# A change to a kernel

A Trainium2 kernel in raw Bass. Each change is traced through the code before it is run; then its result is given, and at the end why.

## The inputs

From the reference program:

~~~python
D_MODEL = 1024
BATCH = 1
SEQ = 1024
DEPTH = 2
DEC_BATCH = 8
DEC_SEQ = 4
PAST_LEN = 2048
PAGE_SIZE = 128
N_A_LAYERS = DEPTH // 2
N_B_LAYERS = DEPTH - N_A_LAYERS
SSM_GROUP = 16
SSM_GROUPS = D_MODEL // SSM_GROUP
SSM_STATE = 64
DT_MIN = 1e-3
DT_MAX = 1e-1
HEAD_DIM = 64
HEADS_PER_BRANCH = D_MODEL // HEAD_DIM
KV_HEADS_PER_BRANCH = 4
Q_PER_KV = HEADS_PER_BRANCH // KV_HEADS_PER_BRANCH
BRANCHES = ((128, 1), (512, 4), (2048, 16))
N_BRANCH = len(BRANCHES)
Q_WIDTH = N_BRANCH * HEADS_PER_BRANCH * HEAD_DIM
KV_WIDTH = N_BRANCH * 2 * KV_HEADS_PER_BRANCH * HEAD_DIM
ATTN_OUT = HEADS_PER_BRANCH * HEAD_DIM
D_FF = 4 * D_MODEL
ROPE_THETA = 10000.0
NORM_EPS = 1e-6
MAX_Q_BLOCK = 128
kernel_name = "yoco_s5_dilated_swa_decode_step"
~~~

The reference program's inputs, by name, type and shape:

~~~text
x_prompt: float32 [1, 1024, 1024]
x_sample: float32 [8, 4, 1024]
cache_kv_w128: float32 [8, 128, 2, 4, 64]
cache_kv_w512: float32 [8, 512, 2, 4, 64]
cache_kv_w2048: float32 [8, 2048, 2, 4, 64]
state_ssm_re: float32 [1, 8, 64, 64]
state_ssm_im: float32 [1, 8, 64, 64]
norm_mix: float32 [2, 1024]
norm_ffn: float32 [2, 1024]
ssm_a_re: float32 [1, 64, 64]
ssm_a_im: float32 [1, 64, 64]
ssm_log_dt: float32 [1, 64]
ssm_b_re: float32 [1, 64, 64, 16]
ssm_b_im: float32 [1, 64, 64, 16]
ssm_c_re: float32 [1, 64, 16, 64]
ssm_c_im: float32 [1, 64, 16, 64]
ssm_d: float32 [1, 1024]
w_glu: float32 [1, 1024, 2048]
kv_norm: float32 [1024]
w_kv: float32 [1024, 1536]
w_q: float32 [1, 1024, 3072]
w_o: float32 [1, 1024, 1024]
w_up: float32 [2, 1024, 4096]
w_down: float32 [2, 4096, 1024]
final_norm: float32 [1024]
~~~

## The kernel

This version passes the check below. Parts that the changes do not touch are left out, as marked.

~~~python
import concourse.bass as bass
from concourse import mybir
from contextlib import ExitStack
F32 = mybir.dt.float32
F32R = mybir.dt.float32r
ACT = mybir.ActivationFunctionType
ALU = mybir.AluOpType
AX = mybir.AxisListType
D = 1024
SEQ = 1024
NS, TS = 8, 4
NSMP = NS * TS
NT = SEQ + NSMP
KT = D // 128
TG, TW = 3, NT // 3
G, PST, GC = 64, 64, 16
NQ = G // 2
L = 8
NCH = SEQ // L
UC = NCH + NS
# ... lines 21 to 28 left out
RS_AT = H_AT + KT * NT * 4
TMP_AT = RS_AT + NT * 4
SMALL_AT = TMP_AT + 2 * NT * 4
XH_AT = SMALL_AT + 4096
XL_AT = XH_AT + KT * NT * 4
HIDH_AT = XL_AT + KT * NT * 4
# ... lines 35 to 44 left out
class Chain:
    def __init__(self, eng, sem, n=0):
        self.eng, self.sem, self.n = eng, sem, n
    def __call__(self, ins):
        self.n += 1
        ins.then_inc(self.sem, 1)
        self.eng.wait_ge(self.sem, self.n)
# ... lines 52 to 56 left out
class Mem:
# ... lines 58 to 61 left out
        self.ps = ctx.enter_context(nc.psum_tensor("PS", [128, 8, 512], F32))
        self.h = self.at("H", [128, KT, NT], F32, H_AT)
        self.rs = self.at("RS", [128, NT], F32, RS_AT)
        self.tmp = self.at("TMP", [128, 2, NT], F32, TMP_AT)
# ... lines 66 to 69 left out
        self.xh = self.at("XH", [128, KT, NT], F32R, XH_AT)
        self.xl = self.at("XL", [128, KT, NT], F32R, XL_AT)
# ... lines 72 to 76 left out
    def at(self, name, shape, dt, offset):
        return self.nc.alloc_sbuf_tensor_at(name, shape, dt, offset=self.base + offset)
    def dram(self, name, shape):
        return self.nc.dram_tensor(name, shape, F32).ap()
class Ahead:
    def __init__(self, nc, m, sig, loads, gain=None):
# ... lines 83 to 86 left out
        for slot, dst, src in self.loads:
            sp.dma_start(dst, src).then_inc(self.w_in[slot], 16)
    def hi(self, act):
        for s in range(2):
            act.wait_ge(self.w_in[s], self.per_slot)
            raw, wh = self.m.raw[:, s, :], self.m.wh[:, s, :]
            if self.gain is None:
                self.nc.scalar.activation(wh, raw, ACT.Copy).then_inc(self.w_hi, 1)
                continue
            for k in range(KT):
                c = slice(256 * k, 256 * k + 256)
                ins = self.nc.scalar.activation(wh[:, c], raw[:, c], ACT.Copy, scale=self.m.gain[:, self.gain, k:k + 1])
            ins.then_inc(self.w_hi, 1)
    def lo(self, dve):
        for s in range(2):
            dve.wait_ge(self.w_hi, s + 1)
            raw, wh, wl = self.m.raw[:, s, :], self.m.wh[:, s, :], self.m.wl[:, s, :]
            if self.gain is None:
                self.nc.vector.tensor_tensor(wl, raw, f32(wh), ALU.subtract).then_inc(self.w_lo, 1)
                continue
            for k in range(KT):
                c = slice(256 * k, 256 * k + 256)
                ins = self.nc.vector.scalar_tensor_tensor(out=wl[:, c], in0=raw[:, c], scalar=self.m.gain[:, self.gain, k:k + 1],
                                                          in1=f32(wh[:, c]), op0=ALU.mult, op1=ALU.subtract)
            ins.then_inc(self.w_lo, 1)
G_MIX0, G_MIX1, G_FFN0, G_FFN1, G_KV, G_FIN, G_SKIP = range(7)
def f32(ap):
    return ap.bitcast(F32)
def load_phase(nc, m, a):
    with ExitStack() as ctx:
        sig = Signals(m, "load")
# ... lines 118 to 121 left out
        block = ctx.enter_context(nc.Block())
# ... lines 123 to 125 left out
        def _(sp):
            xp = a["x_prompt"][0].rearrange("(t p) d -> p t d", p=128)
            sp.dma_start(m.ident[:], a["c_ident"]).then_inc(c_in, 16)
            for i in range(2):
                sp.dma_start(xt[:, 4 * i:4 * i + 4, :], xp[:, 4 * i:4 * i + 4, :]).then_inc(x_in[i], 16)
            sp.dma_start(xt[0:NSMP, 8, :], a["x_sample"].rearrange("n t d -> (n t) d")).then_inc(x_in[2], 16)
        @block.scalar
        def _(act):
            for i, (name, n) in enumerate((("norm_mix", 16), ("norm_ffn", 16))):
                act.dma_start(rows[16 * i:16 * i + 16, :], a[name].rearrange("l (k p) -> (l k) p", p=128)).then_inc(c_in, 16)
            act.dma_start(rows[32:40, :], a["kv_norm"].rearrange("(k p) -> k p", p=128)).then_inc(c_in, 16)
            act.dma_start(rows[40:48, :], a["final_norm"].rearrange("(k p) -> k p", p=128)).then_inc(c_in, 16)
            act.dma_start(rows[48:56, :], a["ssm_d"].rearrange("l (k p) -> (l k) p", p=128)).then_inc(c_in, 16)
            for u in range(1, 18, 2):
                t, half = u // 2, u % 2
                act.wait_ge(turned, u + 1)
                n = nrow(t)
                nc.scalar.activation(m.h[:, 4 * half:4 * half + 4, 128 * t:128 * t + n],
                                     m.ps[:, u % 8, :].rearrange("p (k c) -> p k c", k=4)[:, :, 0:n],
                                     ACT.Copy).then_inc(kept_odd, 1)
# ... lines 146 to 176 left out
def norm_steps(nc, m, ahead=None):
    if m.norm_signals is None:
        sig = Signals(m, "norm")
        m.norm_signals = [sig(n) for n in ("squared", "sq_hi", "sq_lo", "summed", "mean", "root", "rs_step")]
    squared, sq_hi, sq_lo, summed, mean, root, rs_step = m.norm_signals
    now = m.norms
    at = KT * now
# ... lines 184 to 220 left out
        step = Chain(dve, rs_step, 4 * now)
# ... lines 222 to 228 left out
        sig = Signals(m, "split")
        m.split_signals = [sig(n) for n in ("scaled", "x_hi", "x_lo")]
    scaled, x_hi, x_lo = m.split_signals
    at = KT * m.splits
# ... lines 233 to 262 left out
def product(nc, m, bank, wh, wl, xh, xl, kn, sem, ready=None):
# ... lines 264 to 279 left out
def mlp_phase(nc, m, phase, gain, w_up, w_down):
# ... lines 281 to 283 left out
    with ExitStack() as ctx:
        sig = Signals(m, phase)
        ahead = Ahead(nc, m, sig, [(j, m.raw[:, j, :].rearrange("p (k n) -> p k n", k=KT),
# ... lines 287 to 290 left out
        block = ctx.enter_context(nc.Block())
        USED = (2, 4, 8, 12)
        def load(sp, c, j):
            raw = m.raw[:, j % 2, :]
            if j < 2:
                src = up_v[:, :, bass.ds(c * 512 + 256 * j, 256)]
                dst = raw.rearrange("p (k n) -> p k n", k=KT)
            else:
                src = down_v[:, bass.ds(c * 4, 4), 512 * (j - 2):512 * (j - 1)]
# ... lines 300 to 302 left out
        def _(sp):
            ahead.load(sp)
            def body(c):
                for j in range(4):
                    if isinstance(c, int) and c == NC_ - 1 and j >= 2:
                        continue
                    sp.wait_ge(w_lo, 4 * c + j + 1)
                    load(sp, c + (j + 2) // 4, (j + 2) % 4)
            peeled(sp, NC_, body)
# ... lines 312 to 405 left out
def mix_blocks(w, b, gated):
    wv = w.rearrange("(k p) n -> p k n", p=128)
# ... lines 408 to 411 left out
    sig = Signals(m, phase)
# ... lines 413 to 415 left out
def mix_product_phase(nc, m, phase, w, gated, ahead):
    NB = KT if gated else KT // 2
    with ExitStack() as ctx:
        sig = Signals(m, phase)
# ... lines 420 to 424 left out
        block = ctx.enter_context(nc.Block())
# ... lines 426 to 429 left out
        def last(c):
# ... lines 431 to 438 left out
        def _(sp):
            def body(c):
                for s in range(2):
                    if not last(c):
                        sp.wait_ge(w_lo, 2 * c + s + 1)
                        load(sp, 2 * c + s + 2, s)
            loop(sp, body)
        @block.scalar
        def _(act):
            def split_hi(b2, s):
                act.wait_ge(w_in[s], per_load * b2 + per_load)
                nc.scalar.activation(m.wh[:, s, :], m.raw[:, s, :], ACT.Copy).then_inc(w_hi, 1)
            def body(c):
                for s in range(2):
                    if gated:
# ... lines 454 to 456 left out
                        nc.scalar.activation(cols3(m.tmp[:, 0, :]), banks(m, 0), ACT.Sigmoid).then_inc(gate, 1)
# ... lines 458 to 462 left out
        def _(dve):
            def split_lo(n, s):
                dve.wait_ge(w_hi, n + 1)
                nc.vector.tensor_tensor(m.wl[:, s, :], m.raw[:, s, :], f32(m.wh[:, s, :]),
                                        ALU.subtract).then_inc(w_lo, 1)
            def body(c):
                for s in range(2):
                    if gated:
# ... lines 471 to 478 left out
                        nc.vector.tensor_tensor(hv, hv, m.tmp[:, 1, :], ALU.add).then_inc(added, 1)
                    else:
                        for i in range(2):
                            dve.wait_ge(done, 4 * c + 2 * s + i + 1)
                            hv = m.h[:, bass.ds(4 * c + 2 * s + i, 1), :].rearrange("p a (t n) -> p (a t) n", t=TG)
                            nc.vector.tensor_tensor(hv, banks(m, i), hv, ALU.add).then_inc(added, 1)
# ... lines 485 to 488 left out
        def _(pe):
            def body(c):
                first = isinstance(c, int) and c == 0
                for s in range(2):
                    pe.wait_ge(w_lo, 2 * c + s + 1)
                    wh, wl = m.wh[:, s, :], m.wl[:, s, :]
                    for i in range(2):
# ... lines 496 to 501 left out
                                pe.wait_ge(gated_out, 2 * c + s)
                        o = 128 * i
                        product(nc, m, 3 * i, lambda k: wh[:, 256 * k + o:256 * k + o + 128],
                                lambda k: wl[:, 256 * k + o:256 * k + o + 128], m.xh, m.xl, KT, done)
# ... lines 506 to 519 stand in the diff
PI_MAX = 3.1415925
class S5Mem:
# ... lines 522 to 528 stand in the diff
        self.ups = at("UPS", [128, 2, L, UC], F32, STG_AT)
        self.et = at("ET", [128, 4, 2, L, GC], F32, STG_AT)
        self.ksb = at("KSB", [32, 2, 8, 128], F32, STG_AT)
# ... lines 532 to 541 stand in the diff
        self.ldt = at("LDT", [NQ, 2], F32, XS_AT + 13824)
        self.h0r = at("H0R", [128, 2, 2, 128], F32, XS_AT + 13888)
        self.scr = at("SCR", [128, 32, NQ], F32, XS_AT + 15936)
        self.bblk = at("BBLK", [128, NQ, 2, 32], F32, TMP_AT)
        self.ud = m.dram("U_SCRATCH", (D, L, UC))
        self.yd = m.dram("Y_SCRATCH", (D, L, UC))
# ... lines 548 to 550 left out
def by_step(ap):
    return ap.rearrange("p (n t) -> p t n", t=TS)
def s5_norm_phase(nc, m, s, a):
# ... lines 554 to 560 stand in the diff
            pe_part(pe)
        @block.scalar
        def _(act):
            act_part(act)
        @block.vector
        def _(dve):
            nc.vector.memset(s.ups[:, :, 0:TS, NCH:UC], 0.0)
# ... lines 568 to 574 stand in the diff
                nc.vector.scalar_tensor_tensor(out=s.ups[:, k % 2, TS:L, NCH:UC], in0=by_step(m.h[:, k, SEQ:NT]),
                                               scalar=g, in1=by_step(m.rs[:, SEQ:NT]), op0=ALU.mult,
                                               op1=ALU.mult).then_inc(u_made, 1)
        @block.sync
# ... lines 579 to 592 stand in the diff
                pool.dma_start(s.braw[:, i], a["ssm_b_" + n][0].rearrange("(q r) p c -> (r p) q c", r=2)).then_inc(p_in, 16)
                cv = a["ssm_c_" + n][0].rearrange("(b g) c p -> (g c) b p", g=8)
                for r in range(2):
                    pool.dma_start(s.cst[:, i, :, r, :], cv).then_inc(p_in, 16)
                pool.dma_start(s.arow[:, i, :], a["ssm_a_" + n][0].rearrange("(q r) p -> q (r p)", r=2)).then_inc(p_in, 16)
                hv = a["state_ssm_" + n][0].rearrange("n (q r) p -> (n q) (r p)", r=2)
                for j in range(2):
# ... lines 600 to 619 stand in the diff
            shape = list(v.shape)
            shape[axis] = n
            return v.to_broadcast(shape)
        @block.tensor
        def _(pe):
# ... lines 625 to 630 left out
            mm.then_inc(par_t, 1)
            for i in range(2):
                for b in range(8):
# ... lines 634 to 639 stand in the diff
                    pe.wait_ge(e_kept, ch)
                for q in range(4):
                    for i in range(2):
# ... lines 643 to 657 stand in the diff
                    if b >= 2 and half == 0:
                        pe.wait_ge(k_kept, b - 1)
                    for j in range(4):
                        q = 8 * b + 4 * half + j
                        for i in range(2):
                            mm = nc.tensor.matmul(ps[0:32, 4 + 2 * (b % 2) + half, 128 * j:128 * j + 128], s.bblk[:, q, i, :],
# ... lines 664 to 669 stand in the diff
            for q in range(NQ):
                if q >= 4:
                    pe.wait_ge(y_kept0 if q % 2 == 0 else y_kept1, (q - 4) // 2 + 1)
                for r in range(2):
                    bank = 2 * (q % 4) + r
                    half = slice(64 * r, 64 * r + 64)
# ... lines 676 to 685 stand in the diff
            pe.wait_ge(y_kept1, 16)
            for i in range(2):
                nc.tensor.transpose(ps[0:NQ, 0, 128 * i:128 * i + 128], xfin[:, i, :], m.ident[:])
# ... lines 689 to 691 left out
            mm.then_inc(st_t, 1)
        @block.scalar
        def _(act):
            act.wait_ge(step_v, 1)
            nc.scalar.activation(S(3), S(2), ACT.Exp).then_inc(act_v, 1)
            act.wait_ge(step_v, 2)
            nc.scalar.activation(S(5), S(4), ACT.Exp).then_inc(act_v, 1)
# ... lines 699 to 714 stand in the diff
                    act.wait_ge(k_out, 16 * (b - 1))
                nc.scalar.activation(s.ksb[:, b % 2].rearrange("p q n -> p (q n)"),
                                     ps[0:32, 4 + 2 * (b % 2):6 + 2 * (b % 2), :].rearrange("p b n -> p (b n)"),
                                     ACT.Copy).then_inc(k_kept, 1)
            for q in range(1, NQ, 2):
                act.wait_ge(y_done, q + 1)
                nc.scalar.activation(s.u2[:, 2 * q:2 * q + 2, :], ps[:, 2 * (q % 4):2 * (q % 4) + 2, 0:UC],
                                     ACT.Copy).then_inc(y_kept1, 1)
        @block.vector
        def _(dve):
            nc.vector.tensor_copy(s.arow[:, 2, :].rearrange("q (r p) -> q r p", r=2), bc(s.ldt[:], 2, PST)).then_inc(dt_row, 1)
# ... lines 726 to 737 left out
            src = S(6)
            for part in PI_PARTS:
                step(nc.vector.scalar_tensor_tensor(out=S(7), in0=S(10), scalar=-part, in1=src, op0=ALU.mult, op1=ALU.add))
                src = S(7)
# ... lines 742 to 755 left out
            step(nc.vector.tensor_tensor(S(13), S(13), S(14), ALU.add))
            step(nc.vector.tensor_tensor(S(13), S(13), S(12), ALU.mult))
            step(nc.vector.tensor_tensor(S(14), li, ar, ALU.mult))
# ... lines 759 to 766 stand in the diff
            for i, (x, y, op) in enumerate(((0, 1, ALU.subtract), (1, 0, ALU.add))):
                nc.vector.tensor_tensor(qa, s.braw[:, x], zr, ALU.mult)
                step(nc.vector.tensor_tensor(qb, s.braw[:, y], zi, ALU.mult))
                step(nc.vector.tensor_tensor(s.bb[:, i], qa, qb, op))
            for r in range(2):
                half = slice(64 * r, 64 * r + 64)
                last = nc.vector.tensor_copy(s.bblk[half, :, :, 16 * r:16 * r + 16], s.bb[half].rearrange("p i q c -> p q i c"))
# ... lines 774 to 782 left out
            dve.wait_ge(par_t, 2)
            for i in range(2):
                for r in range(2):
# ... lines 786 to 792 stand in the diff
                    dve.wait_ge(et_turned, ch)
                pwr = [bc(s.pw[:, i, 7::-1, qs].rearrange("p t q -> p q t"), 3, GC) for i in range(2)]
                bv = [bc(s.bb[:, i, qs, :], 2, L) for i in range(2)]
                for i, (x, y, op) in enumerate(((0, 1, ALU.subtract), (1, 0, ALU.add))):
                    nc.vector.tensor_tensor(v3(pa, 4, L, GC), pwr[0], bv[x], ALU.mult)
                    step(nc.vector.tensor_tensor(v3(pb, 4, L, GC), pwr[1], bv[y], ALU.mult))
                    ins = nc.vector.tensor_tensor(s.et[:, :, i], v3(pa, 4, L, GC), v3(pb, 4, L, GC), op)
                    if i == 0:
# ... lines 801 to 838 stand in the diff
            step(nc.vector.tensor_tensor(sv[0], sv[0], sv[1], ALU.subtract))
            step(nc.vector.tensor_tensor(sv[2], sv[2], sv[3], ALU.add))
            nc.vector.tensor_tensor(s.sx[:, 0], s.sx[:, 0], sv[0], ALU.add)
            nc.vector.tensor_tensor(s.sx[:, 1], s.sx[:, 1], sv[2], ALU.add).then_inc(scanned, 1)
            for q in range(0, NQ, 2):
                dve.wait_ge(y_done, q + 1)
                nc.vector.tensor_copy(s.u2[:, 2 * q:2 * q + 2, :], ps[:, 2 * (q % 4):2 * (q % 4) + 2, 0:UC]).then_inc(y_kept0, 1)
# ... lines 846 to 898 stand in the diff
                                               in1=s.yp[:, k].rearrange("p t j -> p j t"),
                                               op0=ALU.mult, op1=ALU.add)
                nc.vector.scalar_tensor_tensor(out=t[:, SEQ:NT].rearrange("p (n t) -> p n t", t=TS),
                                               in0=t[:, SEQ:NT].rearrange("p (n t) -> p n t", t=TS), scalar=d,
# ... lines 903 to 927 stand in the diff
        at = m.at
        self.ssb = at("SSB", [128, 3, 4, 256], F32, H_AT)
        self.raw2 = at("RAW2", [128, 2048], F32, H_AT)
# ... lines 931 to 943 left out
        self.qs = at("QS", [128, 3, 8, NSMP], F32, TOP_AT + 3840)
# ... lines 945 to 976 left out
    act_part, pe_part, dve_part, _ = norm_split(nc, m, None, ahead)
    with ExitStack() as ctx:
        spilled = Signals(m, "at")("spilled")
        block = ctx.enter_context(nc.Block())
        @block.sync
        def _(sp):
            ahead.load(sp)
            sp.dma_start(s.hd, m.h[:]).then_inc(spilled, 16)
            sp.wait_ge(spilled, 16)
        @block.tensor
        def _(pe):
            pe_part(pe)
        @block.scalar
        def _(act):
            act_part(act)
        @block.vector
        def _(dve):
            dve_part(dve)
def attention_phase(nc, m, s, a, outs, ahead):
    ps = m.ps
# ... lines 997 to 1008 left out
    with ExitStack() as ctx:
        sig = Signals(m, "at")
# ... lines 1011 to 1013 left out
        scores, maxed, ttr, expd, p_turned, p_kept0, p_kept1, pv, o_kept = (sig(n) for n in (
            "scores", "maxed", "ttr", "expd", "p_turned", "p_kept0", "p_kept1", "pv", "o_kept"))
        k_st, o_st, v_st, vs_st = [sig("k_st0"), sig("k_st1")], [sig(f"o_st{i}") for i in range(RO)], sig("v_st"), sig("vs_st")
        block = ctx.enter_context(nc.Block())
# ... lines 1018 to 1023 left out
        def _(pool):
            pool.dma_start(s.mask[:], a["c_mask"]).then_inc(mask_in, 16)
            for w in range(18):
# ... lines 1027 to 1038 left out
                src = wkv[:, :, 512 * b + 256 * h:512 * b + 256 * h + 256] if st == 0 else \
# ... lines 1040 to 1074 left out
        def _(act):
            def split_hi(w):
# ... lines 1077 to 1081 left out
                for k in range(KT):
                    ins = nc.scalar.activation(wh[:, k, :], raw_view(w)[:, k, :], ACT.Copy, scale=m.gain[:, g, k:k + 1])
                ins.then_inc(w_hi, 1)
            def keep_turned(b, st, t):
                p = PJ * b + 9 * st + t
                act.wait_ge(turn, p + 1)
                src = ps[:, 4 + p % 2, :]
# ... lines 1089 to 1097 left out
            def exps(u, b, t, gl):
# ... lines 1099 to 1102 left out
                for r in range(4):
                    c = 4 * gl + r
                    ins = nc.scalar.activation(s.p[:, u % 2, r, 0:w], s.ssb[:, u % 3, r, 0:w], ACT.Exp, scale=0.125,
# ... lines 1106 to 1139 left out
        def _(dve):
            count = [0]
            def split_lo(w):
# ... lines 1143 to 1145 left out
                for k in range(KT):
                    ins = nc.vector.scalar_tensor_tensor(out=wl[:, k, :], in0=raw_view(w)[:, k, :], scalar=m.gain[:, g, k:k + 1],
# ... lines 1148 to 1307 left out
def sample_phase(nc, m, s, a):
    ps = m.ps
    with ExitStack() as ctx:
        sig = Signals(m, "sm")
# ... lines 1312 to 1314 left out
        p_turned, kept_p, pv, out_kept = (sig(n) for n in ("p_turned", "kept_p", "pv", "out_kept"))
# ... lines 1316 to 1323 left out
        block = ctx.enter_context(nc.Block())
# ... lines 1325 to 1371 left out
        def _(dve):
            nc.vector.memset(qb[:], 0.0).then_inc(qb_zero, 1)
            dve.wait_ge(qb_zero, 1)
            for pair in range(2):
                for kl in range(2):
                    for r in range(2):
                        h0 = 8 * pair + 4 * kl + r
                        q0 = 4 * pair + 2 * kl
                        for b in range(3):
                            ins = nc.vector.tensor_copy(qb[64 * kl:64 * kl + 64, b, pair, :, h0:h0 + 3:2],
# ... lines 1382 to 1398 left out
            for pair in range(2):
                for kl in range(2):
                    for r in range(2):
                        h0 = 4 * pair + 2 * kl
                        src = pv_v[64 * kl:64 * kl + 64, pair, :, 4 * kl + r:4 * kl + r + 3:2]
# ... lines 1404 to 1467 left out
def combine_phase(nc, m, s, ahead):
    ps = m.ps
    with ExitStack() as ctx:
        sig = Signals(m, "co")
        o_in, h_in, step_s, ex, exd, summed, turned, x_hi, x_lo = (sig(n) for n in (
# ... lines 1473 to 1477 left out
        block = ctx.enter_context(nc.Block())
# ... lines 1479 to 1493 left out
        def _(act):
            for t in range(NTT):
                act.wait_ge(ex, t + 1)
                nc.scalar.activation(cc[:, t % 2, 5:8, :], cc[:, t % 2, 2:5, :], ACT.Exp).then_inc(exd, 1)
                act.wait_ge(turned, t + 1)
                b = 2 * (t % 2)
                nc.scalar.activation(m.xh[:, :, 128 * t:128 * t + 128], ps[:, b:b + 2, :].rearrange("p b (k n) -> p (b k) n", k=4),
                                     ACT.Copy).then_inc(x_hi, 1)
                if t == NTT - 2:
                    ahead.hi(act)
            nc.scalar.activation(m.xh[:, :, SEQ:NT], s.at_s[:], ACT.Copy).then_inc(x_hi, 1)
# ... lines 1505 to 1536 left out
        def _(pe):
            for t in range(NTT):
                pe.wait_ge(summed, t + 1)
                if t >= 2:
                    pe.wait_ge(x_lo, t - 1)
                for k in range(KT):
                    mm = nc.tensor.transpose(ps[:, 2 * (t % 2) + k // 4, 128 * (k % 4):128 * (k % 4) + 128],
                                             o3[:, t % 2, 0, 128 * k:128 * k + 128], m.ident[:])
                mm.then_inc(turned, 1)
def final_phase(nc, m, outs):
    ps = m.ps
    with ExitStack() as ctx:
        sig = Signals(m, "fin")
        act_part, pe_part, dve_part, _ = norm_steps(nc, m)
        scaled, turned, kept0, kept1 = (sig(n) for n in ("scaled", "turned", "kept0", "kept1"))
        y_out = [sig("y_out0"), sig("y_out1")]
        yf = m.at("YF", [128, KT, NT], F32, XH_AT)
        yr = m.at("YR", [128, 2, D], F32, XL_AT)
        block = ctx.enter_context(nc.Block())
# ... lines 1556 to 1558 left out
        def _(pe):
            pe_part(pe)
            pe.wait_ge(scaled, KT)
            for t in range(9):
                n = rows(t)
                if t >= 2:
                    pe.wait_ge(kept0, t - 1)
                    pe.wait_ge(kept1, t - 1)
                for k in range(KT):
                    mm = nc.tensor.transpose(ps[0:n, 4 + 2 * (t % 2) + k // 4, 128 * (k % 4):128 * (k % 4) + 128],
                                             yf[:, k, 128 * t:128 * t + n], m.ident[:])
                mm.then_inc(turned, 1)
        @block.scalar
        def _(act):
            act_part(act)
            for t in range(9):
                n = rows(t)
                act.wait_ge(turned, t + 1)
                if t >= 2:
                    act.wait_ge(y_out[t % 2], 16 * (t // 2))
                nc.scalar.activation(yr[0:n, t % 2, 0:512], ps[0:n, 4 + 2 * (t % 2), :], ACT.Copy).then_inc(kept0, 1)
        @block.vector
        def _(dve):
            dve_part(dve)
            for k in range(KT):
                nc.vector.scalar_tensor_tensor(out=yf[:, k, :], in0=m.h[:, k, :], scalar=m.gain[:, G_FIN, k:k + 1],
                                               in1=m.rs[:], op0=ALU.mult, op1=ALU.mult).then_inc(scaled, 1)
            for t in range(9):
                n = rows(t)
                dve.wait_ge(turned, t + 1)
                if t >= 2:
                    dve.wait_ge(y_out[t % 2], 16 * (t // 2))
                nc.vector.tensor_copy(yr[0:n, t % 2, 512:1024], ps[0:n, 5 + 2 * (t % 2), :]).then_inc(kept1, 1)
        @block.sync
        def _(sp):
            for t in range(9):
                n = rows(t)
                sp.wait_ge(kept0, t + 1)
                sp.wait_ge(kept1, t + 1)
                dst = outs[0][0, 128 * t:128 * t + 128, :] if t < NTT else outs[1].rearrange("n t d -> (n t) d")
                sp.dma_start(dst, yr[0:n, t % 2, :]).then_inc(y_out[t % 2], 16)
            sp.wait_ge(y_out[0], 16 * 5)
            sp.wait_ge(y_out[1], 16 * 4)
def program(nc, a, outs):
    with ExitStack() as ctx:
# ... lines 1604 to 1611 stand in the diff
        mlp_phase(nc, m, "mlp0", G_FFN0, a["w_up"][0], a["w_down"][0])
        kv = attention_ahead(nc, m, a)
        attention_norm_phase(nc, m, at, kv)
# ... lines 1615 to 1621 left out
_SHAPES = [(1, SEQ, D), (NS, TS, D)] + [(1, min(w, SEQ), 2, NKV, HD) for w, _ in BR] + [(NS, TS, 2, NKV, HD)] * 3 \
    + [(1, 1, G, PST)] * 2 + [(1, NS, G, PST)] * 2
def _constants(np):
# ... lines 1625 to 1628 left out
    for b, (_, dil) in enumerate(BR):
# ... lines 1630 to 1647 left out
    nn, tt = np.arange(32) // TS, np.arange(32) % TS
# ... lines 1649 to 1657 left out
def kernel(**inputs):
# ... lines 1659 to 1665 left out
    outs = [nc.dram_tensor(f"out_{i}", s, F32, kind="ExternalOutput").ap() for i, s in enumerate(_SHAPES)]
# ... lines 1667 to 1669 left out
~~~

## The check

Each version is built for the chip and then run in the instruction-level simulator with its race detector on. The run must end, and the outputs must be finite and agree with the reference within bounds. A version can fail by a data race, a semaphore race, a deadlock, NaN or inf, wrong values, a read of memory that it has not written, or a refusal by the build. The simulator fills memory that was never written with NaN and refuses most reads of bytes that still belong to an earlier tile.

## Change 1, to the kernel above

~~~diff
--- before.py
+++ after.py
@@ -506,14 +506,15 @@
             loop(pe, body)
 U2_AT = XH_AT
 XS_AT = U2_AT + G * UC * 4
-T_AT = XS_AT + (NCH + 1) * 2 * NQ * 4
+T_AT = XS_AT + UC * 2 * NQ * 4
 W_AT = T_AT + G * 128 * 4
 STG_AT = W_AT + NQ * 2 * 144 * 4
 PW_AT = STG_AT + 2 * L * UC * 4
 CRI_AT = PW_AT + 2 * 9 * NQ * 4
 BB_AT = CRI_AT + 2 * NQ * GC * 4
-H0_AT = BB_AT + 2 * NQ * GC * 4
-SX_AT = H0_AT + 2 * NS * NQ * 4
+LAM_AT = BB_AT + 2 * NQ * GC * 4
+SX_AT = LAM_AT + 4 * NQ * 4
+YPS_AT = SX_AT + 2 * NS * NQ * 4
 TWO_PI_INV = 0.15915494309189535
 MAGIC = 12582912.0
 PI_PARTS = (6.28125, 0.0019340515136718750, 1.2556659146e-06)
@@ -522,7 +523,7 @@
     def __init__(self, m):
         at = m.at
         self.u2 = at("U2", [128, G, UC], F32, U2_AT)
-        self.xs = at("XS", [128, NCH + 1, 2, NQ], F32, XS_AT)
+        self.xs = at("XS", [128, UC, 2, NQ], F32, XS_AT)
         self.e = at("E", [128, NQ, 2, 128], F32, T_AT)
         self.t = at("T", [128, G, 128], F32, T_AT)
         self.w = at("W", [128, NQ, 2, 9, GC], F32, W_AT)
@@ -532,10 +533,13 @@
         self.pw = at("PW", [128, 2, 9, NQ], F32, PW_AT)
         self.cri = at("CRI", [128, 2, NQ, GC], F32, CRI_AT)
         self.bb = at("BB", [128, 2, NQ, GC], F32, BB_AT)
-        self.h0 = at("H0", [128, 2, NS, NQ], F32, H0_AT)
+        self.h0 = at("H0", [128, 2, NS, NQ], F32, SMALL_AT + 1824)
+        self.lam = at("LAM", [128, 2, 2, NQ], F32, LAM_AT)
+        self.wt = at("WT", [128, 4, 9, GC], F32, STG_AT + 4096)
+        self.ncr = at("NCR", [128, NQ, GC], F32, STG_AT + 4096 + 2304)
         self.sx = at("SX", [128, 2, NS, NQ], F32, SX_AT)
-        self.yp = at("YP", [128, KT, L, NCH], F32, HIDH_AT)
-        self.yps = at("YPS", [128, KT, TS, NS], F32, HIDH_AT + KT * SEQ * 4)
+        self.yp = at("YP", [128, KT, L, NCH], F32, T_AT)
+        self.yps = at("YPS", [128, KT, TS, NS], F32, YPS_AT)
         self.braw = at("BRAW", [128, 2, NQ, GC], F32, XS_AT)
         self.cst = at("CST", [128, 2, 8, 2, PST], F32, XS_AT + 4096)
         self.arow = at("AROW", [NQ, 3, 128], F32, XS_AT + 12288)
@@ -554,7 +558,8 @@
     with ExitStack() as ctx:
         sig = Signals(m, "u")
         act_part, pe_part, dve_part, _ = norm_steps(nc, m)
-        zeroed, u_made, u_out, u_in, p_in = sig("zeroed"), sig("u_made"), sig("u_out"), sig("u_in"), sig("p_in")
+        u_made, p_in = sig("u_made"), sig("p_in")
+        u_out = [sig("u_out0"), sig("u_out1")]
         block = ctx.enter_context(nc.Block())
         @block.tensor
         def _(pe):
@@ -568,7 +573,7 @@
             dve_part(dve)
             for k in range(KT):
                 if k >= 2:
-                    dve.wait_ge(u_out, 16 * (k - 1))
+                    dve.wait_ge(u_out[k % 2], 16 * (k // 2))
                 g = m.gain[:, G_MIX0, k:k + 1]
                 nc.vector.scalar_tensor_tensor(out=s.ups[:, k % 2, :, 0:NCH], in0=by_chunk(m.h[:, k, 0:SEQ]), scalar=g,
                                                in1=by_chunk(m.rs[:, 0:SEQ]), op0=ALU.mult, op1=ALU.mult).then_inc(u_made, 1)
@@ -579,14 +584,9 @@
         def _(sp):
             for k in range(KT):
                 sp.wait_ge(u_made, 2 * k + 2)
-                if k:
-                    sp.wait_ge(u_out, 16 * k)
-                sp.dma_start(s.ud[128 * k:128 * k + 128], s.ups[:, k % 2]).then_inc(u_out, 16)
-            sp.wait_ge(u_out, 16 * KT)
-            src = s.ud.rearrange("(g c) t n -> c t g n", c=GC)
-            for t in range(L):
-                sp.dma_start(s.u2[GC * t:GC * t + GC, :, :], src[:, t]).then_inc(u_in, 16)
-            sp.wait_ge(u_in, 16 * L)
+                if k >= 2:
+                    sp.wait_ge(u_out[k % 2], 16 * (k // 2))
+                sp.dma_start(s.ud[128 * k:128 * k + 128], s.ups[:, k % 2]).then_inc(u_out[k % 2], 16)
         @block.gpsimd
         def _(pool):
             for i, n in enumerate(("re", "im")):
@@ -600,20 +600,23 @@
                     pool.dma_start(s.h0r[:, i, j, :], hv[128 * j:128 * j + 128, :]).then_inc(p_in, 16)
             pool.dma_start(s.ldt[:], a["ssm_log_dt"][0].rearrange("(q r) -> q r", r=2)).then_inc(p_in, 16)
             pool.wait_ge(p_in, 16 * 13)
-def s5_phase(nc, m, s, outs):
+    return u_out
+def s5_phase(nc, m, s, outs, u_out):
     ps = m.ps
     with ExitStack() as ctx:
         sig = Signals(m, "s5")
         dt_row, par_t, par_v, act_v, step_v = sig("dt_row"), sig("par_t"), sig("par_v"), sig("act_v"), sig("step_v")
-        bb_ready, w_ready, et_ready, et_turned, e_kept = (sig(n) for n in ("bb_ready", "w_ready", "et_ready", "et_turned", "e_kept"))
-        inc_done, inc_kept, k_done, k_kept, k_out, t_zero, t_in = (sig(n) for n in ("inc_done", "inc_kept", "k_done", "k_kept", "k_out", "t_zero", "t_in"))
-        scanned, y_done, y_kept0, y_kept1, y_out, y_in, st_t, st_kept, st_out = (sig(n) for n in (
-            "scanned", "y_done", "y_kept0", "y_kept1", "y_out", "y_in", "st_t", "st_kept", "st_out"))
+        w_ready, et_ready, et_turned, e_kept = (sig(n) for n in ("w_ready", "et_ready", "et_turned", "e_kept"))
+        inc_done, inc_kept, k_done, k_kept, k_out, t_in = (sig(n) for n in ("inc_done", "inc_kept", "k_done", "k_kept", "k_out", "t_in"))
+        u_in, c_ready, w_step = sig("u_in"), sig("c_ready"), sig("w_step")
+        scanned, y_done, y_kept0, y_kept1, y_out0, y_out1, y_in, st_t, st_kept, st_out = (sig(n) for n in (
+            "scanned", "y_done", "y_kept0", "y_kept1", "y_out0", "y_out1", "y_in", "st_t", "st_kept", "st_out"))
         block = ctx.enter_context(nc.Block())
+        y_out = [y_out0, y_out1]
         S = lambda i: s.scr[:, i, :]
         strow = m.at("STROW", [128, 6, 128], F32, BB_AT)
-        xfin = m.at("XFIN", [128, 2, NQ], F32, SMALL_AT + 1856)
-        xtmp = m.at("XTMP", [128, 2, 2, NQ], F32, SMALL_AT + 1344)
+        xfin = m.at("XFIN", [128, 2, NQ], F32, TMP_AT + 8192)
+        xtmp = m.at("XTMP", [128, 2, 2, NQ], F32, SMALL_AT + 1312)
         stmp = m.at("STMP", [128, 4, NS, NQ], F32, CRI_AT)
         def bc(ap, axis, n):
             v = ap.unsqueeze(axis)
@@ -634,6 +637,18 @@
                     mm = nc.tensor.transpose(ps[:, 2 + 2 * i + b // 4, 128 * (b % 4):128 * (b % 4) + 128],
                                              s.cst[:, i, b].rearrange("p r c -> p (r c)"), m.ident[:])
             mm.then_inc(par_t, 1)
+            def increments(ch):
+                pe.wait_ge(e_kept, ch + 1)
+                if ch == 0:
+                    pe.wait_ge(u_in, 16 * L)
+                for q in range(4 * ch, 4 * ch + 4):
+                    if q >= 4:
+                        pe.wait_ge(inc_kept, q - 3)
+                    for i in range(2):
+                        for r in range(2):
+                            mm = nc.tensor.matmul(ps[64 * r:64 * r + 64, q % 4, UC * i:UC * i + UC],
+                                                  s.e[:, q, i, 64 * r:64 * r + 64], s.u2[:, 2 * q + r, :], start=True, stop=True)
+                    mm.then_inc(inc_done, 1)
             for ch in range(8):
                 pe.wait_ge(et_ready, ch + 1)
                 if ch:
@@ -643,15 +658,9 @@
                         mm = nc.tensor.transpose(ps[:, 6 + q // 2, 256 * (q % 2) + 128 * i:256 * (q % 2) + 128 * i + 128],
                                                  s.et[:, q, i].rearrange("p t c -> p (t c)"), m.ident[:])
                 mm.then_inc(et_turned, 1)
-            for q in range(NQ):
-                pe.wait_ge(e_kept, q // 4 + 1)
-                if q >= 4:
-                    pe.wait_ge(inc_kept, q - 3)
-                for i in range(2):
-                    for r in range(2):
-                        mm = nc.tensor.matmul(ps[64 * r:64 * r + 64, q % 4, UC * i:UC * i + UC],
-                                              s.e[:, q, i, 64 * r:64 * r + 64], s.u2[:, 2 * q + r, :], start=True, stop=True)
-                mm.then_inc(inc_done, 1)
+                if ch:
+                    increments(ch - 1)
+            increments(7)
             for b in range(4):
                 pe.wait_ge(w_ready, 1)
                 for half in range(2):
@@ -664,6 +673,7 @@
                                                   s.w[:, q, i, 0:L, :].rearrange("p t c -> p (t c)"), start=(i == 0), stop=(i == 1))
                 mm.then_inc(k_done, 1)
             pe.wait_ge(t_in, 16 * 16)
+            pe.wait_ge(u_in, 16 * (L + TS))
             pe.wait_ge(scanned, 1)
             pe.wait_ge(inc_kept, NQ)
             pe.wait_ge(k_kept, 4)
@@ -676,10 +686,8 @@
                     nc.tensor.matmul(ps[:, bank, 0:UC], s.t[:, 2 * q + r, :], s.u2[:, 2 * q + r, :], start=True, stop=True)
                     for i in range(2):
                         wv = s.w[half, q, i, 1:9, :].rearrange("p t c -> p (t c)")
-                        nc.tensor.matmul(ps[:, bank, 0:NCH], wv, s.xs[half, 0:NCH, i, q], start=False, stop=False,
-                                         skip_group_check=True)
-                        mm = nc.tensor.matmul(ps[64:128, bank, NCH:UC], wv[:, 0:64], s.h0[half, i, :, q],
-                                              start=False, stop=False, skip_group_check=True)
+                        mm = nc.tensor.matmul(ps[:, bank, 0:UC], wv, s.xs[half, 0:UC, i, q], start=False, stop=False,
+                                              skip_group_check=True)
                 mm.then_inc(y_done, 1)
             pe.wait_ge(scanned, 2)
             pe.wait_ge(y_kept0, 16)
@@ -699,16 +707,20 @@
             act.wait_ge(step_v, 9)
             nc.scalar.activation(S(8), S(7), ACT.Sin).then_inc(act_v, 1)
             nc.scalar.activation(S(9), S(7), ACT.Sin, scale=0.5).then_inc(act_v, 1)
+            def keep_increments(ch):
+                for q in range(4 * ch, 4 * ch + 4):
+                    act.wait_ge(inc_done, q + 1)
+                    v = ps[:, q % 4, 0:2 * UC].rearrange("p (i n) -> p n i", i=2)
+                    nc.scalar.activation(s.xs[:, 1:NCH + 1, :, q], v[:, 0:NCH, :], ACT.Copy)
+                    nc.scalar.activation(s.sx[:, :, :, q], ps[:, q % 4, 0:2 * UC].rearrange("p (i n) -> p i n", i=2)[:, :, NCH:UC],
+                                         ACT.Copy).then_inc(inc_kept, 1)
             for ch in range(8):
                 act.wait_ge(et_turned, ch + 1)
                 nc.scalar.activation(s.e[:, 4 * ch:4 * ch + 4].rearrange("p q i s -> p (q i s)"),
                                      ps[:, 6:8, :].rearrange("p b n -> p (b n)"), ACT.Copy).then_inc(e_kept, 1)
-            for q in range(NQ):
-                act.wait_ge(inc_done, q + 1)
-                v = ps[:, q % 4, 0:2 * UC].rearrange("p (i n) -> p n i", i=2)
-                nc.scalar.activation(s.xs[:, 1:NCH + 1, :, q], v[:, 0:NCH, :], ACT.Copy)
-                nc.scalar.activation(s.sx[:, :, :, q], ps[:, q % 4, 0:2 * UC].rearrange("p (i n) -> p i n", i=2)[:, :, NCH:UC],
-                                     ACT.Copy).then_inc(inc_kept, 1)
+                if ch:
+                    keep_increments(ch - 1)
+            keep_increments(7)
             for b in range(4):
                 act.wait_ge(k_done, b + 1)
                 if b >= 2:
@@ -759,8 +771,8 @@
             step(nc.vector.tensor_tensor(S(15), S(11), ai, ALU.mult))
             step(nc.vector.tensor_tensor(S(14), S(14), S(15), ALU.subtract))
             step(nc.vector.tensor_tensor(S(14), S(14), S(12), ALU.mult))
-            pa = s.w[:, 0:8].rearrange("p q i t c -> p (q i t c)")
-            pb = s.w[:, 8:16].rearrange("p q i t c -> p (q i t c)")
+            pa = s.w[:, 28:30].rearrange("p q i t c -> p (q i t c)")
+            pb = s.w[:, 30:32].rearrange("p q i t c -> p (q i t c)")
             v3 = lambda ap, n, x, y: ap[:, 0:n * x * y].rearrange("p (n x y) -> p n x y", n=n, x=x)
             zr, zi = bc(S(13), 2, GC), bc(S(14), 2, GC)
             qa, qb = pa[:, 0:NQ * GC].rearrange("p (q c) -> p q c", c=GC), pb[:, 0:NQ * GC].rearrange("p (q c) -> p q c", c=GC)
@@ -786,7 +798,13 @@
                     half = slice(64 * r, 64 * r + 64)
                     src = ps[half, 2 + 2 * i:4 + 2 * i, :].rearrange("p b (q r c) -> p (b q) r c", r=2, c=GC)[:, :, r, :]
                     last = nc.vector.tensor_copy(s.cri[half, i], src)
-            step(last)
+            last.then_inc(c_ready, 1)
+            for i in range(2):
+                nc.vector.tensor_copy(s.lam[:, 0, i], s.pw[:, 0, 8, :])
+            nc.vector.tensor_copy(s.lam[:, 1, 0], s.pw[:, 1, 8, :])
+            nc.vector.tensor_scalar(s.lam[:, 1, 1], s.pw[:, 1, 8, :], -1.0, None, ALU.mult)
+            for i in range(2):
+                dve.wait_ge(u_out[i], 16 * (KT // 2))
             for ch in range(8):
                 qs = slice(4 * ch, 4 * ch + 4)
                 if ch:
@@ -801,38 +819,18 @@
                         step(ins)
                 ins.then_inc(et_ready, 1)
                 dve.wait_ge(et_ready, ch + 1)
-            dve.wait_ge(inc_done, NQ)
-            wa, wb = [s.t[:, 18 * j:18 * j + 18, :].rearrange("p g n -> p (g n)")[:, 0:2304].rearrange(
-                "p (q t c) -> p q t c", t=9, c=GC) for j in range(2)]
-            for h in range(2):
-                qs = slice(16 * h, 16 * h + 16)
-                pv = [bc(s.pw[:, i, :, qs].rearrange("p t q -> p q t"), 3, GC) for i in range(2)]
-                cv = [bc(s.cri[:, i, qs, :], 2, 9) for i in range(2)]
-                nc.vector.tensor_tensor(wa, pv[0], cv[0], ALU.mult)
-                step(nc.vector.tensor_tensor(wb, pv[1], cv[1], ALU.mult))
-                step(nc.vector.tensor_tensor(s.w[:, qs, 0], wa, wb, ALU.subtract))
-                step(nc.vector.tensor_tensor(wa, pv[1], cv[0], ALU.mult))
-                nc.vector.tensor_tensor(wb, pv[0], cv[1], ALU.mult)
-                step(nc.vector.tensor_scalar(wa, wa, -1.0, None, ALU.mult))
-                ins = nc.vector.tensor_tensor(s.w[:, qs, 1], wa, wb, ALU.subtract)
-                if h == 0:
-                    step(ins)
-                else:
-                    ins.then_inc(w_ready, 1)
-            dve.wait_ge(w_ready, 1)
-            nc.vector.memset(s.t[:], 0.0).then_inc(t_zero, 1)
             dve.wait_ge(inc_kept, NQ)
             step(nc.vector.memset(s.xs[:, 0], 0.0))
             tt = xtmp[:]
-            lam8 = bc(s.pw[:, :, 8, :], 2, 2)
             for j in range(NCH):
-                step(nc.vector.tensor_tensor(tt, lam8, bc(s.xs[:, j], 1, 2), ALU.mult))
+                step(nc.vector.tensor_tensor(tt, s.lam[:], bc(s.xs[:, j], 1, 2), ALU.mult))
                 step(nc.vector.tensor_tensor(s.xs[:, j + 1], s.xs[:, j + 1], tt[:, 0], ALU.add))
-                nc.vector.tensor_tensor(s.xs[:, j + 1, 0], s.xs[:, j + 1, 0], tt[:, 1, 1], ALU.subtract)
-                step(nc.vector.tensor_tensor(s.xs[:, j + 1, 1], s.xs[:, j + 1, 1], tt[:, 1, 0], ALU.add))
-            nc.vector.tensor_copy(xfin[:], s.xs[:, NCH]).then_inc(scanned, 1)
+                step(nc.vector.tensor_tensor(s.xs[:, j + 1], s.xs[:, j + 1], tt[:, 1, ::-1], ALU.add))
+            step(nc.vector.tensor_copy(xfin[:], s.xs[:, NCH]))
+            nc.vector.tensor_copy(s.xs[:, NCH:UC].rearrange("p n i q -> p i n q"), s.h0[:]).then_inc(scanned, 1)
             lam4 = [bc(s.pw[:, i, 4, :], 1, NS) for i in range(2)]
             sv = [stmp[:, i] for i in range(4)]
+            dve.wait_ge(w_ready, 1)
             for j, (x, y) in enumerate(((0, 0), (1, 1), (0, 1), (1, 0))):
                 last = nc.vector.tensor_tensor(sv[j], s.h0[:, x], lam4[y], ALU.mult)
             step(last)
@@ -846,53 +844,91 @@
             dve.wait_ge(st_t, 1)
             nc.vector.tensor_copy(strow[0:NQ, 0:2, :].rearrange("p i n -> p (i n)"), ps[0:NQ, 0, 0:256])
             nc.vector.tensor_copy(strow[:, 2:6, :].rearrange("p i n -> p (i n)"), ps[:, 1, :]).then_inc(st_kept, 1)
+        @block.gpsimd
+        def _(pool):
+            pool.wait_ge(c_ready, 1)
+            for i in range(2):
+                pool.wait_ge(u_out[i], 16 * (KT // 2))
+            wstep = Chain(pool, w_step)
+            wstep(nc.gpsimd.tensor_scalar(s.ncr[:], s.cri[:, 0], -1.0, None, ALU.mult))
+            for ch in range(8):
+                qs = slice(4 * ch, 4 * ch + 4)
+                if ch == 7:
+                    pool.wait_ge(et_ready, 8)
+                pv = [bc(s.pw[:, i, :, qs].rearrange("p t q -> p q t"), 3, GC) for i in range(2)]
+                cr, ci, ncr = (bc(x, 2, 9) for x in (s.cri[:, 0, qs, :], s.cri[:, 1, qs, :], s.ncr[:, qs, :]))
+                for i, (x, y) in enumerate(((cr, 0), (ncr, 1))):
+                    nc.gpsimd.tensor_tensor(s.w[:, qs, i], pv[y], x, ALU.mult)
+                    wstep(nc.gpsimd.tensor_tensor(s.wt[:], pv[1 - y], ci, ALU.mult))
+                    ins = nc.gpsimd.tensor_tensor(s.w[:, qs, i], s.w[:, qs, i], s.wt[:], ALU.subtract)
+                    if (ch, i) == (7, 1):
+                        ins.then_inc(w_ready, 1)
+                    else:
+                        wstep(ins)
+            pool.wait_ge(inc_done, NQ)
+            nc.gpsimd.memset(s.t[:], 0.0).then_inc(w_ready, 1)
+            yk = s.yd.rearrange("(k p) t n -> k p t n", p=128)
+            for rg in range(4):
+                pool.wait_ge(y_out[rg % 2], 16 * L * (rg // 2 + 1))
+                for k in (2 * rg, 2 * rg + 1):
+                    pool.dma_start(s.yp[:, k], yk[k, :, :, 0:NCH]).then_inc(y_in, 16)
+                    pool.dma_start(s.yps[:, k], yk[k, :, 0:TS, NCH:UC]).then_inc(y_in, 16)
+            pool.wait_ge(y_in, 32 * KT)
         @block.sync
         def _(sp):
+            src = s.ud.rearrange("(g c) t n -> c t g n", c=GC)
+            for i in range(2):
+                sp.wait_ge(u_out[i], 16 * (KT // 2))
+            for t in range(L):
+                sp.dma_start(s.u2[GC * t:GC * t + GC, :, :], src[:, t]).then_inc(u_in, 16)
+            sp.wait_ge(inc_done, NQ)
+            for t in range(TS):
+                sp.dma_start(s.u2[GC * t:GC * t + GC, :, NCH:UC], src[:, TS + t, :, NCH:UC]).then_inc(u_in, 16)
             for b in range(4):
                 sp.wait_ge(k_kept, b + 1)
                 if b:
                     sp.wait_ge(k_out, 16 * b)
                 sp.dma_start(s.kd[:, 8 * b:8 * b + 8, :], s.ksb[:, b % 2]).then_inc(k_out, 16)
             sp.wait_ge(k_out, 64)
-            sp.wait_ge(t_zero, 1)
+            sp.wait_ge(w_ready, 2)
             tv = s.t[:].rearrange("p (q r) n -> p q r n", r=2)
             for t in range(L):
                 for r in range(2):
                     sp.dma_start(tv[GC * t:GC * t + GC, :, r, GC * t:128],
                                  s.kd[16 * r:16 * r + 16, :, 0:128 - GC * t]).then_inc(t_in, 16)
             yv = s.yd.rearrange("(g c) t n -> c t g n", c=GC)
-            sp.wait_ge(y_kept0, 16)
-            sp.wait_ge(y_kept1, 16)
-            for t in range(L):
-                sp.dma_start(yv[:, t], s.u2[GC * t:GC * t + GC, :, :]).then_inc(y_out, 16)
+            for rg in range(4):
+                sp.wait_ge(y_kept0, 4 * rg + 4)
+                sp.wait_ge(y_kept1, 4 * rg + 4)
+                if rg >= 2:
+                    sp.wait_ge(y_out[rg % 2], 16 * L * (rg // 2))
+                gs = slice(16 * rg, 16 * rg + 16)
+                for t in range(L):
+                    sp.dma_start(yv[:, t, gs], s.u2[GC * t:GC * t + GC, gs, :]).then_inc(y_out[rg % 2], 16)
             sp.wait_ge(st_kept, 1)
             for i in range(2):
                 sp.dma_start(outs[8 + i].rearrange("a b (q r) p -> (a b q) (r p)", r=2), strow[0:NQ, i, :]).then_inc(st_out, 16)
                 ov = outs[10 + i].rearrange("a n (q r) p -> (a n q) (r p)", r=2)
                 for j in range(2):
                     sp.dma_start(ov[128 * j:128 * j + 128, :], strow[:, 2 + 2 * i + j, :]).then_inc(st_out, 16)
-            sp.wait_ge(y_out, 16 * L)
-            yk = s.yd.rearrange("(k p) t n -> k p t n", p=128)
-            for k in range(KT):
-                sp.dma_start(s.yp[:, k], yk[k, :, :, 0:NCH]).then_inc(y_in, 16)
-                sp.dma_start(s.yps[:, k], yk[k, :, TS:L, NCH:UC]).then_inc(y_in, 16)
-            sp.wait_ge(y_in, 32 * KT)
             sp.wait_ge(st_out, 96)
 def s5_gelu_phase(nc, m, s, ahead):
     with ExitStack() as ctx:
         sig = Signals(m, "gelu")
         u_made, summed, gelu, x_hi, x_lo = sig("u_made"), sig("summed"), sig("gelu"), sig("x_hi"), sig("x_lo")
         ge = m.at("GELU", [128, 2, NT], F32, TOP_AT)
+        order = [KT - 1] + list(range(KT - 1))
         block = ctx.enter_context(nc.Block())
         @block.vector
         def _(dve):
-            def add(k):
-                t = m.tmp[:, k % 2, :]
-                if k >= 2:
-                    dve.wait_ge(gelu, k - 1)
+            def add(i):
+                k = order[i]
+                t = m.tmp[:, i % 2, :]
+                if i >= 2:
+                    dve.wait_ge(gelu, i - 1)
                 nc.vector.scalar_tensor_tensor(out=t, in0=m.h[:, k, :], scalar=m.gain[:, G_MIX0, k:k + 1], in1=m.rs[:],
                                                op0=ALU.mult, op1=ALU.mult).then_inc(u_made, 1)
-                dve.wait_ge(u_made, k + 1)
+                dve.wait_ge(u_made, i + 1)
                 d = m.gain[:, G_SKIP, k:k + 1]
                 nc.vector.scalar_tensor_tensor(out=t[:, 0:SEQ].rearrange("p (j t) -> p j t", t=L),
                                                in0=t[:, 0:SEQ].rearrange("p (j t) -> p j t", t=L), scalar=d,
@@ -903,25 +939,28 @@
                                                in1=s.yps[:, k].rearrange("p t n -> p n t"),
                                                op0=ALU.mult, op1=ALU.add).then_inc(summed, 1)
             add(0)
-            ahead.lo(dve)
-            for k in range(KT):
-                if k + 1 < KT:
-                    add(k + 1)
-                dve.wait_ge(x_hi, k + 1)
-                nc.vector.tensor_tensor(m.xl[:, k, :], ge[:, k % 2, :], f32(m.xh[:, k, :]), ALU.subtract).then_inc(x_lo, 1)
+            for i, k in enumerate(order):
+                if i + 1 < KT:
+                    add(i + 1)
+                if i == 4:
+                    ahead.lo(dve)
+                dve.wait_ge(x_hi, i + 1)
+                nc.vector.tensor_tensor(m.xl[:, k, :], ge[:, i % 2, :], f32(m.xh[:, k, :]), ALU.subtract).then_inc(x_lo, 1)
         @block.sync
         def _(sp):
+            sp.wait_ge(summed, 1)
             ahead.load(sp)
         @block.scalar
         def _(act):
-            ahead.hi(act)
-            for k in range(KT):
-                act.wait_ge(summed, k + 1)
-                if k >= 2:
-                    act.wait_ge(x_lo, k - 1)
-                nc.scalar.activation(ge[:, k % 2, :], m.tmp[:, k % 2, :], ACT.Gelu_apprx_tanh).then_inc(gelu, 1)
-                act.wait_ge(gelu, k + 1)
-                nc.scalar.activation(m.xh[:, k, :], ge[:, k % 2, :], ACT.Copy).then_inc(x_hi, 1)
+            for i, k in enumerate(order):
+                act.wait_ge(summed, i + 1)
+                if i >= 2:
+                    act.wait_ge(x_lo, i - 1)
+                nc.scalar.activation(ge[:, i % 2, :], m.tmp[:, i % 2, :], ACT.Gelu_apprx_tanh).then_inc(gelu, 1)
+                act.wait_ge(gelu, i + 1)
+                nc.scalar.activation(m.xh[:, k, :], ge[:, i % 2, :], ACT.Copy).then_inc(x_hi, 1)
+                if i == 3:
+                    ahead.hi(act)
 RO = 4
 class AttnMem:
     def __init__(self, m):
@@ -1604,8 +1643,8 @@
         m = Mem(nc, ctx)
         s5, at = S5Mem(m), AttnMem(m)
         load_phase(nc, m, a)
-        s5_norm_phase(nc, m, s5, a)
-        s5_phase(nc, m, s5, outs)
+        u_out = s5_norm_phase(nc, m, s5, a)
+        s5_phase(nc, m, s5, outs, u_out)
         glu = mix_ahead(nc, m, "glu", a["w_glu"][0], True)
         s5_gelu_phase(nc, m, s5, glu)
         mix_product_phase(nc, m, "glu", a["w_glu"][0], True, glu)
~~~

### Trace

1. Hunks, in order.
   - Layout: XS grows to UC=136 rows. H0 moves to SMALL+1824. New LAM, WT, NCR. YP moves onto T_AT, YPS to a new tail.
   - Norm phase: `u_out` splits by parity; the u2 load and final waits leave.
   - s5 signals: `t_zero` and `bb_ready` go; `u_in`, `c_ready`, `w_step`, `y_out0/1` come. XFIN and XTMP move.
   - PE/ACT: increments interleave with the et transposes (banks 0-3 beside 6-7).
   - PE y: one matmul over 0:UC replaces the h0 matmul.
   - DVE: pa/pb go to w[28:32]; `lam` appears; the scan is rewritten; W and the memset of T leave for Pool.
   - Pool: builds W, zeroes T, loads yp/yps.
   - SP: loads u2, reloads sample columns, writes y in four groups.
   - Gelu: order 7,0..6; ahead load, hi and lo are delayed.

2. Space. From XH_AT: 34816 (U2) + 34816 (XS) + 32768 (T) + 36864 (W) + 8704 + 2304 + 4096 + 4096 + 512 (LAM) + 2048 (SX) + 1024 (YPS) = 162048. Below XH: 33792 + 4224 + 8448 + 4096 = 50560. The sum is 212608 bytes; the Trainium skill's SBUF page gives 224 KiB less 16 KiB scratch, about 208 KiB. That leaves a few hundred bytes if `H_AT` is zero and `base` is no higher than the first usable byte. Both are in left-out lines, so this closes only on the printed sum.

3. Small overlaps. XTMP is 512 bytes, SMALL+1312..1824; H0 is 2048 bytes, 1824..3872, under 4096. What sits below 1312 is left out. BBLK takes 8192 bytes of TMP, XFIN 256 after it, ending at 8448, the exact size. WT: STG+4096..6400; NCR: ..8448, under 8704; ET ends at 4096. KSB covers 8192 bytes of STG on partitions 0-31. Could it hit WT or NCR while Pool reads them? ACT writes KSB after `k_done`, after `w_ready` 1, which is on Pool's last subtract. Closed.

4. Norm handover. Parity sems: k=2 waits u_out[0]>=16, k=7 waits u_out[1]>=48, each slot's own count. In s5, DVE before et, Pool before NCR and SP before u2 each wait 64 on both, four DMAs each. `Signals(m, ...)` takes m rather than the stack, as norm_signals does.

5. Interleaved increments. ch=0: transposes, et_turned 1. ch=1: e_kept 1, transposes, et_turned 2, then q=0..3 after e_kept 1 and u_in 128. ACT: e_kept 1, e_kept 2, then keeps q=0..3. Of ACT's signals PE ch=2 needs e_kept 2 only, then q=4 needs inc_kept 1, which ACT gives after e_kept 2. Tail: increments(7) needs e_kept 8, given before ACT's keep_increments(6). No cycle. Banks 2-3 earlier hold the C transposes; DVE copies them out before et_ready 1, which PE waits for.

6. Does ACT's early write of xs hit BRAW, CST or SCR, which share XS? It starts after inc_done 1, which needs et_ready 2. By then DVE has built bb, cri and pw; the et loop reads only pw and bb. Lines 774-782 precede it. CST was read by PE before par_t 2. Closed.

7. W on Pool. `c_ready` rides the last cri copy, behind pw and the other copies on DVE. i=0: pr*cr - pi*ci. i=1: pi*(-cr) - pr*ci; both equal the old forms. The product into w is unsignalled, but the next Pool op's wait follows it, and each core touches its own partitions. WT is rewritten only after the subtract's wait. pa/pb hold 576 floats each; uses need 512. They sit in q=28..31, and ch 7 waits et_ready 8. Closed.

8. `w_ready` has two increments, both Pool: the subtract, then the memset. Could the wait at 1 be met by the memset? The Trainium skill has each Pool core start N+1 only after its share of N, and completion needs all cores, so the order holds. The memset waits inc_done 32, hence E is dead.

9. Scan. lam = [[re,re],[im,-im]]; tt[1] = (im*xr, -im*xi); reversed, it adds -im*xi to real and im*xr to imaginary. Same recurrence, every step waited. j=127 writes xs[128]; XFIN copies it under `step`, then xs[128:136] takes h0, and that copy signals scanned 1. Moving 0:UC therefore meets states 0..127 then h0, all written.

10. Samples. Increments run with samples in steps 4..7 and zeros in 0..3, giving the last four powers, with lam4 on h0. After inc_done 32, SP rewrites u2 rows t=0..3, columns NCH:UC, from step TS+t; PE waits u_in 192. Outputs at t=0..3 see inputs 0..3 only, since T is filled from column 16t on, and h0 enters through w[1:9] at every t. `yps` now reads 0:TS, which matches. The overwrite against the first load is ordered through PE's 128 wait.

11. YP over T while PE still multiplies. yp[k] is bytes 4096k..4096k+4095, that is T groups 8k..8k+7. Group rg loads k=2rg, 2rg+1: T groups 16rg..16rg+15, q=8rg..8rg+7. Pool waits y_out, which SP issued after y_kept0 and y_kept1 reached 4rg+4, all those q. Counts: rg=0 128 on y_out0, rg=1 128 on y_out1, rg=2 256 on y_out0, rg=3 256 on y_out1; SP waits 128 before reusing a parity, so no later DMA fills an earlier count. Channels 256rg..256rg+255 match on both sides. Closed.

12. stmp on CRI now needs Pool done with cri: `dve.wait_ge(w_ready, 1)` stands before the first sv write. PE's K stage sees BBLK through c_ready to w_ready and through et_ready.

13. Gelu. yp[7] ends at XH+102400; where raw starts is left out. SP's load waits `summed` 1, and add(0) handles k=7, the highest slice. Slots use i throughout: add(i) waits gelu i-1, ACT waits x_lo i-1. ACT hi after i=3; DVE at i=4 runs add(5) on gelu 4, already given, then waits w_hi. ACT i=4 needs summed 5, given at DVE's i=3. No cycle; the consumers of xh/xl come after the block.

14. Weighing: no fault was found on the printed lines. The riskiest new access is the yp DMA into T under running matmuls, closed by `pool.wait_ge(y_out[rg % 2], 16 * L * (rg // 2 + 1))`. Residual risk lies in the tight space margin and the unseen SMALL contents. The forecast is a pass.

Verdict before the run: it passes the check (chance of passing: 80 in 100).

### Result

The version passed the check.

## Why change 1 passed

A near version failed with a data race:

~~~text
RaceCondition: Single-core race (core 0)
WRITE(STMP_485) without proper synchronization with prior op READ(CRI_72) which is Pool instruction #19, but this WRITE is only synchronized with Pool instructions through #17.
Prior Instruction I-2277 :  PL TensorScalarPtr wait:S[u_u_out1]>=64 out=[dt.float32@NCR_77_set:[[512, 128], [1, 512]]] in=[dt.float32@CRI_72_set:[[1024, 128], [1, 512]], -1] op0=AluOpType.mult reverse0=False op1=AluOpType.bypass reverse1=False apply_transpose=False is_tensor_scalar_addr=False is_scalar_tensor_tensor=False is_tensor_tensor_scan=False negate_second_output=False  update:S[s5_w_step]++1
[cut]
~~~

From that version to this one:

~~~diff
--- before.py
+++ after.py
@@ -831,4 +831,5 @@
             lam4 = [bc(s.pw[:, i, 4, :], 1, NS) for i in range(2)]
             sv = [stmp[:, i] for i in range(4)]
+            dve.wait_ge(w_ready, 1)
             for j, (x, y) in enumerate(((0, 0), (1, 1), (0, 1), (1, 0))):
                 last = nc.vector.tensor_tensor(sv[j], s.h0[:, x], lam4[y], ALU.mult)
~~~

The easiest break lies in where W is built. The change moves that work from the vector engine to Pool, so `s.cri` is now read by a different engine from the one that later reuses its bytes. `stmp` is placed at `CRI_AT` and takes 4 x 8 x 32 x 4 = 4096 bytes, all of CRI. In the old code one engine read `s.cri` and later wrote `sv`, with `dve.wait_ge(w_ready, 1)` between them.

The new version keeps that wait, placed before the loop that writes `sv[j]`. `w_ready` reaches 1 on Pool's last subtract, by which time `wstep` has waited on the op that fills `s.ncr` and on every product with `ci`. The products with `cr` carry no increment of their own, but each stands in Pool's order, on the same partitions, ahead of a product that `wstep` waits on. The first product of the last pair reads `s.ncr`, not `s.cri`.

The near version lacks only this line. Its message names `WRITE(STMP_485)` against `READ(CRI_72)` by Pool's `TensorScalarPtr` into `NCR_77`. That is `wstep(nc.gpsimd.tensor_scalar(s.ncr[:], s.cri[:, 0], ...))`, the first of Pool's reads. The deciding rule, shown by code and message, is that a write from another engine to reused bytes needs a wait, or a barrier, covering the last read. `inc_kept`, which the scan waits for, says nothing of Pool's W work.

On a chip. No chip run of this version is shown, and a pass in the simulator leaves that open.

The trace in hindsight. The forecast was right. Step 12 decided it: it names `stmp` on CRI and the `dve.wait_ge(w_ready, 1)` ahead of the first `sv` write, which is exactly what the near version loses.

Step 6 has one false clause: "the et loop reads only pw and bb". That loop also reads `pa` and `pb`, which sit in W at q = 28..31. The conclusion stands, since neither lies in XS.

Steps 2, 3 and 13 rest partly on left-out lines: `H_AT` and `base`, the lower part of SMALL, and the place of `raw`. The pass settles for the checker that the layout fits and that no read of those regions failed.

To carry over. When work moves to another engine, look for every buffer that aliases its inputs, and check that the next writer on the old engine waits for the moved work's last read.
